# A change to a kernel

A Trainium2 kernel in Tile. Each change is traced through the code before it is run; then its result is given, and at the end why.

## The inputs

From the reference program:

~~~python
D_MODEL = 1024
BATCH = 1
SEQ = 512
DEPTH = 2
HEAD_DIM = 64
A_HEADS = 6
A_PATTERNS = ((128, 1), (512, 4), (2048, 16))
B_HEADS = 5
B_QK_DIM = 32
B_V_DIM = 64
C_HEADS = 5
C_Q_RANK = 192
C_KV_RANK = 128
C_NOPE_DIM = 64
C_ROPE_DIM = 32
C_V_DIM = 64
C_ROPE_THETA = 10000.0
ROPE_THETA = 500000.0
ROPE_FRACTION = 4
IN_COLS = (A_HEADS * HEAD_DIM, A_HEADS * HEAD_DIM, A_HEADS * HEAD_DIM,
           B_HEADS * 2 * B_QK_DIM, B_HEADS * 2 * B_QK_DIM, B_HEADS * B_V_DIM,
           C_Q_RANK, C_KV_RANK, C_ROPE_DIM)
IN_WIDTH = sum(IN_COLS)
MIX_WIDTH = A_HEADS * HEAD_DIM + B_HEADS * B_V_DIM + C_HEADS * C_V_DIM
N_EXPERTS = 16
CAPACITY_FACTOR = 2
EXPERT_FF = 1408
Q_BLOCK = 128
NORM_EPS = 1e-6
SUBLN_EPS = 1e-5
NEG_INF = -1e30
kernel_name = 'hybrid_dilated_diff_mla_ec_encoder'
_drawn_inputs = setup_inputs
def setup_inputs(seed: int = 0) -> dict:
    key = jax.random.key(seed)
    ks = jax.random.split(key, 24)
    f32 = jnp.float32
    def nrm(k, shape, fan_in):
        return jax.random.normal(k, shape, f32) * (fan_in ** -0.5)
    def gain(k, shape):
        return 1.0 + 0.02 * jax.random.normal(k, shape, f32)
    x = jax.random.normal(ks[0], (BATCH, SEQ, D_MODEL), f32)
    offsets = jax.random.randint(ks[1], (BATCH, 1), 0, 1024)
    positions = (jnp.arange(SEQ, dtype=jnp.int32)[None, :] + offsets).astype(jnp.int32)
    return {
        'x': x,
        'positions': positions,
        'attn_norm_g': gain(ks[2], (DEPTH, D_MODEL)),
        'w_in': nrm(ks[3], (DEPTH, D_MODEL, IN_WIDTH), D_MODEL),
        'lam_q1': 0.1 * jax.random.normal(ks[4], (DEPTH, B_QK_DIM), f32),
        'lam_k1': 0.1 * jax.random.normal(ks[5], (DEPTH, B_QK_DIM), f32),
        'lam_q2': 0.1 * jax.random.normal(ks[6], (DEPTH, B_QK_DIM), f32),
        'lam_k2': 0.1 * jax.random.normal(ks[7], (DEPTH, B_QK_DIM), f32),
        'diff_subln_g': gain(ks[8], (DEPTH, B_V_DIM)),
        'mla_q_norm_g': gain(ks[9], (DEPTH, C_Q_RANK)),
        'mla_w_uq': nrm(ks[10], (DEPTH, C_Q_RANK, C_HEADS * (C_NOPE_DIM + C_ROPE_DIM)), C_Q_RANK),
        'mla_kv_norm_g': gain(ks[11], (DEPTH, C_KV_RANK)),
        'mla_w_ukv': nrm(ks[12], (DEPTH, C_KV_RANK, C_HEADS * (C_NOPE_DIM + C_V_DIM)), C_KV_RANK),
        'dil_out_g': gain(ks[13], (DEPTH, A_HEADS * HEAD_DIM)),
        'mla_out_g': gain(ks[14], (DEPTH, C_HEADS * C_V_DIM)),
        'w_out': nrm(ks[15], (DEPTH, MIX_WIDTH, D_MODEL), MIX_WIDTH),
        'ffn_norm_g': gain(ks[16], (DEPTH, D_MODEL)),
        'w_router': nrm(ks[17], (DEPTH, D_MODEL, N_EXPERTS), D_MODEL),
        'w_gate': nrm(ks[18], (DEPTH, N_EXPERTS, D_MODEL, EXPERT_FF), D_MODEL),
        'w_up': nrm(ks[19], (DEPTH, N_EXPERTS, D_MODEL, EXPERT_FF), D_MODEL),
        'w_down': nrm(ks[20], (DEPTH, N_EXPERTS, EXPERT_FF, D_MODEL), EXPERT_FF),
        'final_norm_g': gain(ks[21], (D_MODEL,)),
    }
def setup_inputs(seed=0):
    import zlib
    import numpy as np
    out = dict(_drawn_inputs(seed))
    spreads = {}
    factors = {'lam_q1': 2.934,
     'lam_q2': 7.34,
     'lam_k2': 3.576,
     'diff_subln_g': 4.299,
     'mla_q_norm_g': 4.434,
     'mla_kv_norm_g': 2.698,
     'dil_out_g': 3.372,
     'mla_out_g': 3.927,
     'ffn_norm_g': 3.528,
     'final_norm_g': 2.776}
    for name, (base, spread) in spreads.items():
        noise = np.random.default_rng([zlib.crc32(name.encode()), seed]).standard_normal(out[name].shape)
        drawn = base * np.exp(spread * noise) if base else spread * noise
        out[name] = __import__('jax').numpy.asarray(drawn.astype(out[name].dtype))
    for name, factor in factors.items():
        out[name] = (out[name] * factor).astype(out[name].dtype)
    return out
~~~

## The kernel

This version passes the check below. Parts that the changes do not touch are left out, as marked.

~~~python
import math
from contextlib import ExitStack
import numpy as np
import concourse.bass as bass
import concourse.tile as tile
from concourse import mybir
from concourse.masks import make_identity
from concourse._compat import with_exitstack
F32 = mybir.dt.float32
F32R = mybir.dt.float32r
BF16 = mybir.dt.bfloat16
I32 = mybir.dt.int32
U32 = mybir.dt.uint32
AF = mybir.ActivationFunctionType
ALU = mybir.AluOpType
AX = mybir.AxisListType
PSUM = bass.MemoryType.PSUM
DRAM = bass.MemoryType.DRAM
P = 128
S = 512
D = 1024
L = 2
NT = S // P
KD = D // P
E = 16
FF = 1408
NJ = FF // P
# ... lines 28 to 34 stand in the diff
L_ON = "ppvvvvvv"
W_AT = [56, 58, 62, 63, 64, 65, 66, 67]
FILL = {65: 3, 66: 3, 67: 6, 68: 6, 69: 6, 70: 3, 71: 3, 72: 3, 73: 3, 74: 3, 75: 3, 76: 3}
SPLIT_IN = [2, 3, 2, 3] + [0, 2, 3] * 3 + [0] + [2, 3] * 4
LAG = 4
PART_ON = "vvvv"
START = [[6, 2, 2, 2, 4], [4, 0, 0, 0, 0]]
COPY_AT = (1, 7)
EARLY = [[(0, 1)], [(1, 1), (2, 1)], [(3, 1)], [(4, 1)], [(5, 1)], [(6, 1)], [(7, 1)], [], []]
FILL_AT = 2
END_ON = "avavav"
MARK_AT = 5
KEEP = (20, 21, 22, 23)
WARM_0 = ()
WARM_A = (256,)
# ... lines 50 to 67 stand in the diff
PB = 9
RB = 24
SA = 64 ** -0.5
SB = 32 ** -0.5
SC = 96 ** -0.5
BIG = 1.0e30
TWO_PI = 6.283185
INV_A = [1.0, 0.193922758102417, 0.03760603070259094, 0.00729266507551074, 0.001414213445968926,
         0.00027424818836152554, 5.3182957344688475e-05, 1.0313385246263351e-05]
INV_B = [1.0, 0.03760603070259094, 0.001414213445968926, 5.3182957344688475e-05]
INV_C = [1.0, 0.5623413324356079, 0.3162277638912201, 0.17782793939113617, 0.10000000149011612,
         0.05623412877321243, 0.03162277862429619, 0.017782794311642647, 0.009999999776482582,
         0.005623413249850273, 0.003162277862429619, 0.0017782794311642647, 0.0010000000474974513,
         0.000562341301701963, 0.0003162277862429619, 0.00017782794020604342]
SHUF_A = [i ^ 8 if i < 16 else i for i in range(32)]
SHUF_B = [i ^ 4 if i < 8 else i for i in range(32)]
SHUF_C = [i ^ 16 for i in range(32)]
PG_Q, PG_KV, PG_MIX, PG_LAM, PG_WR, PG_FFN, PG_N = 0, 2, 3, 11, 139, 267, 283
CN_INV, CN_MIXS, CN_MIXE, CN_BS, CN_REST, CN_TOK, CN_N = 0, 1, 17, 81, 86, 89, 93
ORDER = [6, 11, 7, 12, 8, 13, 9, 14, 10, 15, 0, 1, 2, 3, 4, 5]
def twelve_bits(v, n):
    out, rest = [], v
    for _ in range(n):
        m, e = math.frexp(rest)
        piece = math.ldexp(math.floor(m * 4096.0), e - 12)
        out.append(piece)
        rest -= piece
    return out
@with_exitstack
def body(ctx, tc, x_in, pos, w_in, w_uq, w_ukv, w_out, w_gate, w_up, w_down, gatt, gfin, params, consts, band, sel, out):
    nc = tc.nc
    cp = ctx.enter_context(tc.tile_pool(name="cp", bufs=1))
    ring = ctx.enter_context(tc.tile_pool(name="ring", bufs=1, reuse_waits="tile"))
    pp = ctx.enter_context(tc.tile_pool(name="pp", bufs=8, space=PSUM))
    dp = ctx.enter_context(tc.tile_pool(name="dp", bufs=1, space=DRAM))
    uid = [0]
    def nm(s):
        uid[0] += 1
        return f"{s}_{uid[0]}"
    def bank():
        return pp.tile([P, 512], F32, tag="ps", name=nm("ps"))
    state = {"extra": None}
    def slot(tag):
        return ring.tile([P, SLOT], F32, tag=tag, name=nm("slot"))
    def load(src):
        v = state["extra"]()
        tc.keep_in_program_order(nc.sync.dma_start(v, src))
        return v
    cn = cp.tile([P, CN_N], F32, name="cn")
    x = cp.tile([P, NT, D], F32, name="x")
    gcol = cp.tile([P, L, KD], F32, name="gcol")
# ... lines 119 to 133 left out
    def row_rstd(pool, ss, n, eps):
        v = pool.tile([P, 8], F32, tag="rr", bufs=RB, name=nm("v"))[:, :1]
        nc.vector.tensor_scalar(v, ss, 1.0 / n, eps, op0=ALU.mult, op1=ALU.add)
        return power(pool, v, 1)
    def make_angles(pool):
        iota_i = pool.tile([P, S], I32, tag="P", bufs=PB, name="iota_i")[:, :P]
# ... lines 140 to 143 left out
        w = [pool.tile([P, S], F32, tag="P", bufs=PB, name=f"tabw{i}").rearrange("p (a b) -> p a b", a=4) for i in range(2)]
# ... lines 145 to 159 left out
        def steps():
            yield tc.keep_in_program_order(V.tensor_copy(ang, pi))
            yield V.tensor_scalar(ang, ang, cn[:, CN_INV : CN_INV + 1], None, op0=ALU.mult)
            yield V.tensor_scalar(ah, ang, 4097.0, None, op0=ALU.mult)
# ... lines 164 to 166 left out
            yield V.tensor_scalar(f, ah, c[0], None, op0=ALU.mult)
            yield from frac(f)
            for part, piece in ((al, c[0]), (ah, c[1])):
                yield V.tensor_scalar(u, part, piece, None, op0=ALU.mult)
                yield from frac(u)
                yield V.tensor_add(f, f, u)
            yield V.tensor_scalar(ah, ah, c[2], None, op0=ALU.mult)
            yield V.scalar_tensor_tensor(ah, al, c[1], ah, op0=ALU.mult, op1=ALU.add)
# ... lines 175 to 180 left out
        def sines():
            got = []
            for src, tag in ((f, "w0"), (u, "w1")):
                wide = pool.tile([P, S], F32, tag=tag, name=f"wide_{tag}")
                nc.gpsimd.memset(wide, 0.0)
                for t in range(NT):
                    q = slice(32 * t, 32 * t + 32)
                    nc.scalar.activation(wide[q, t * P : (t + 1) * P], src[q], AF.Sin, scale=TWO_PI)
# ... lines 189 to 191 left out
    def make_tables(tabs, sl, cs, sn):
        for i in range(6):
            pt = bank()
            nc.tensor.matmul(pt, sl[:, i * P : (i + 1) * P], cs if i % 2 == 0 else sn, start=True, stop=True)
            q = slice(0, P) if i < 4 else slice(64, 96)
# ... lines 197 to 201 left out
    def attention(l, ap, wk, op):
# ... lines 203 to 216 left out
        for tag, bufs, size in (("P", PB, S), ("st", 4, 4 * S), ("lq", 3, 8), ("lp", 4, 8), ("pad", 1, PAD), *((f"pt{i}", 1, 4 * S) for i in range(4)), ("rr", RB, 8), ("w0", 2, S), ("w1", 2, S), ("w2", 2, S), ("w3", 2, S), ("a", 2, E)):
            for _ in range(bufs):
                wk.tile([P, size], F32, tag=tag, bufs=bufs, name=nm("lay"))
        rb = wk.tile([P, S], F32, tag="P", bufs=PB, name="rb")
        xh = op.tile([P, KD, S], F32R, tag="big", name="xh")
# ... lines 222 to 234 left out
        chunks = [(gi, cols, range(KD)) for gi, (_, _, parts) in enumerate(plan) for cols in parts]
        feature_major = len(chunks)
        chunks += [(gi, ((0, plan[gi][1]),), range(k, k + 2)) for gi in (5, 6) for k in range(0, KD, 2)]
        loaded = []
        def fetch():
            if len(loaded) < len(plan):
                c0, n, _ = plan[len(loaded)]
                v = slot(f"s{(len(loaded) + 2) % RING}")[:, : KD * n].rearrange("p (k f) -> p k f", k=KD)
# ... lines 243 to 260 left out
        def weigh(i):
            if i < len(chunks):
                gi, cols, ks = chunks[i]
                for a, m in cols:
                    v = loaded[gi][:, ks[0] : ks[-1] + 1, a : a + m]
                    g = gcol[:, l, ks[0] : ks[-1] + 1].unsqueeze(2).to_broadcast([P, len(ks), m])
                    tc.keep_in_program_order(nc.gpsimd.tensor_tensor(v, v, g, op=ALU.mult))
        def split(i):
            gi, cols, ks = chunks[i]
# ... lines 270 to 272 left out
            w = wk.tile([P, 2 * KD * P], F32R, tag=f"pt{SPLIT_IN[i]}", bufs=1, name=nm("w"))[:, : 2 * len(ks) * n].rearrange("p (c k f) -> p c k f", c=2, k=len(ks))
            o = 0
            for a, m in cols:
                src = loaded[gi][:, ks[0] : ks[-1] + 1, a : a + m]
                nc.scalar.copy(w[:, 0, :, o : o + m], src)
                nc.vector.tensor_tensor(w[:, 1, :, o : o + m], src, w[:, 0, :, o : o + m].bitcast(F32), op=ALU.subtract)
# ... lines 279 to 281 left out
        def turn_x(t):
            for h in range(2):
# ... lines 284 to 289 left out
                nc.vector.tensor_tensor(xl[h][:, :, t * P : (t + 1) * P], pv, hv.bitcast(F32), op=ALU.subtract)
        def row_norms():
# ... lines 292 to 298 left out
            nc.vector.tensor_scalar(v, ss, 1.0 / D, 1e-6, op0=ALU.mult, op1=ALU.add)
# ... lines 300 to 322 left out
        def get_lam():
# ... lines 324 to 329 left out
            nc.vector.tensor_scalar(neglam, neglam, lam_init, None, op0=ALU.subtract)
            tc.keep_in_program_order(nc.vector.tensor_mul(mixg, pg[:, PG_MIX : PG_MIX + 8], cn[:, CN_MIXS + 8 * l : CN_MIXS + 8 * l + 8]))
        def rope(ps, dst, lo, hi, cos, sin, scale, shuf):
            raw = wk.tile([P, S], F32, tag="w0", name=nm("raw"))
            nc.vector.scalar_tensor_tensor(raw[lo:hi], ps, scale, rb[lo:hi], op0=ALU.mult, op1=ALU.mult)
            sw = wk.tile([P, S], F32, tag="w1", name=nm("sw"))
            nc.vector.stream_shuffle(sw[lo:hi], raw[lo:hi], shuf)
            rc = wk.tile([P, S], F32, tag="w2", name=nm("rc"))
            nc.gpsimd.tensor_tensor(rc[lo:hi], raw[lo:hi], cos[lo:hi], op=ALU.mult)
            nc.vector.tensor_tensor(sw[lo:hi], sw[lo:hi], sin[lo:hi], op=ALU.mult)
            nc.vector.tensor_tensor(dst, rc[lo:hi], sw[lo:hi], op=ALU.add)
        cqn = [cqn2[:, 0], tab_c[0:64, 0], cqn2[:, 1]]
        neglam = cp.tile([P, 1], F32, tag="neglam", name=nm("neglam"))
        mixg = cp.tile([P, KD], F32, tag="mixg", name=nm("mixg"))
        sq, cqr = {}, {}
        tabs = []
        def post_c(i, m):
            def go(b):
                n = min(m, 64) if i == 1 else m
                sq[i] = wk.tile([P, S], F32, tag="P", bufs=PB, name=nm("sq"))
                cqr[i] = wk.tile([P, S], F32, tag="P", bufs=PB, name=nm("cqr"))
                nc.vector.tensor_tensor(cqr[i][:n], b[:n], rb[:n], op=ALU.mult)
                nc.scalar.activation(sq[i][:n], cqr[i][:n], AF.Square)
                if i == 1:
# ... lines 354 to 356 left out
                    nc.vector.tensor_tensor(krope[64:96, 1], roped, krope[64:96, 0].bitcast(F32), op=ALU.subtract)
            return go
        def c_sums():
            ps = bank()
            for t in range(NT):
                q = slice(t * P, (t + 1) * P)
# ... lines 363 to 366 left out
            nc.vector.tensor_scalar(v[:, 0:4], ps[:, 0:4], 1.0 / 192, 1e-6, op0=ALU.mult, op1=ALU.add)
            nc.vector.tensor_scalar(v[:, 4:8], ps[:, 4:8], 1.0 / 128, 1e-6, op0=ALU.mult, op1=ALU.add)
            sq["r"] = power(wk, v, 8)
        def c_scale():
            for i0, i1, parts in ((0, 4, ((0, P, PG_Q), (1, 64, PG_Q + 1))), (4, 8, ((2, P, PG_KV),))):
# ... lines 372 to 374 left out
                for i, n, g in parts:
                    nc.vector.scalar_tensor_tensor(cqn[i][:n], cqr[i][:n], pg[:n, g : g + 1], b[:n], op0=ALU.mult, op1=ALU.mult)
# ... lines 377 to 381 left out
        def halves(roped):
            hi = wk.tile([P, S], F32R, tag="P", bufs=PB, name=nm("hi"))
            lo = wk.tile([P, S], F32R, tag="P", bufs=PB, name=nm("lo"))
            nc.scalar.copy(hi, roped)
            nc.vector.tensor_tensor(lo, roped, hi.bitcast(F32), op=ALU.subtract)
            return hi.bitcast(F32), lo.bitcast(F32)
        def post_b(j):
            def go(b):
                roped = wk.tile([P, S], F32, tag="w3", name=nm("roped"))
                rope(b, roped, 0, P, tabs[2], tabs[3], cn[:, CN_BS + j : CN_BS + j + 1], SHUF_B)
                hi, lo = halves(roped)
                for r0, r1 in ((0, P),) if j != 2 else ((0, 64), (64, P)):
                    m0, m1 = 4 * j + r0 // 32, 4 * j + r1 // 32
                    for c, part in enumerate((hi, lo, hi, lo) if m0 < 10 else (hi, hi, lo, lo)):
                        nc.sync.dma_start(bst_d[l][32 * c : 32 * c + 32, m0:m1, :].rearrange("r m s -> m r s"), part[r0:r1])
            return go
        def post_a(j):
            def go(b):
                roped = wk.tile([P, S], F32, tag="w3", name=nm("roped"))
                rope(b, roped, 0, P, tabs[0], tabs[1], -SA if j < 3 else 1.0, SHUF_A)
                for c, part in enumerate(halves(roped)):
                    for i in range(2) if j > 2 else (c,):
                        h = 2 * (j % 3)
                        nc.sync.dma_start(ast_d[l][h : h + 2, 64 * i : 64 * i + 64, 0 if j < 3 else 1 + c, :], part)
# ... lines 406 to 428 left out
        def head_C(h):
            qk = []
            def prep(n):
                keep = {}
# ... lines 433 to 435 left out
                def up():
# ... lines 437 to 440 left out
                    keep["bq"], keep["k"] = bq, bk
                def out_q():
                    keep["q"] = q = wk.tile([P, S], F32, tag="w2", name=nm("q"))
                    nc.scalar.activation(q[0:96], keep["bq"][0:96], AF.Copy, scale=-SC)
                def hold_k():
                    kr = wk.tile([P, S], F32, tag="w3", name=nm("kr"))
                    nc.scalar.copy(kr[0:64], keep["k"][0:64])
                    keep["k"] = kr
                def out_k():
                    nc.scalar.copy(qk[0][0:64, 2], keep["k"][0:64])
                    nc.vector.tensor_tensor(qk[0][0:64, 3], keep["k"][0:64], qk[0][0:64, 2].bitcast(F32), op=ALU.subtract)
                V = nc.vector if n <= 0 else nc.gpsimd
                def turn_q():
                    keep["sw"] = sw = wk.tile([P, S], F32, tag="w1", name=nm("sw"))
                    nc.vector.stream_shuffle(sw[64:96], keep["q"][64:96], SHUF_C)
                    nc.gpsimd.tensor_tensor(keep["q"][64:96], keep["q"][64:96], tab_c[64:96, 0], op=ALU.mult)
                def mul_q():
                    V.tensor_tensor(keep["sw"][64:96], keep["sw"][64:96], tab_c[64:96, 1], op=ALU.mult)
                def add_q():
                    V.tensor_tensor(keep["q"][64:96], keep["q"][64:96], keep["sw"][64:96], op=ALU.add)
                def split_q():
                    nc.scalar.copy(qk[0][0:96, 0], keep["q"][0:96])
                    V.tensor_tensor(qk[0][0:96, 1], keep["q"][0:96], qk[0][0:96, 0].bitcast(F32), op=ALU.subtract)
# ... lines 464 to 482 left out
        def least(ps, mn, t):
            if t is None:
                nc.vector.tensor_reduce(mn, ps, axis=AX.X, op=ALU.min)
            else:
                o0 = 384 - t * P
                nc.vector.tensor_tensor_reduce(out=ps, in0=ps, in1=bandt[:, o0 : o0 + S], scale=1.0, scalar=3.0e38, op0=ALU.add, op1=ALU.min, accum_out=mn)
        def expo(ps, mn, lcol):
            e = wk.tile([P, S], F32, tag="P", bufs=PB, name=nm("P"))
            nc.scalar.activation(e, ps, AF.Exp, bias=mn, scale=-1.0, accum_out=lcol)
            return e
        def unit(n, score, masked, lcol, maps, keep):
# ... lines 494 to 503 left out
            def exps():
# ... lines 505 to 508 left out
                keep[n] = es[0]
            def mix():
                nc.vector.reciprocal(ls[1], ls[1])
                nc.vector.scalar_tensor_tensor(ls[1], ls[1], neglam, lcol, op0=ALU.mult, op1=ALU.mult)
                nc.vector.scalar_tensor_tensor(es[0], es[1], ls[1], es[0], op0=ALU.mult, op1=ALU.add)
# ... lines 514 to 517 left out
                at(n + 2, 4, mix)
        units = [(m, i, t) for m in range(8) for t in range(NT) for i in range(2)]
        ent, pairs = {}, {}
        def turn(n):
            m, i, t = units[n]
            e, pt = ent.pop(n), pairs[m][0][i]
            b = bank()
            for kc in range(NT):
                nc.tensor.transpose(b[:, kc * P : (kc + 1) * P], e[:, kc * P : (kc + 1) * P], ident)
            def evac():
                bv = b.rearrange("p (k s) -> p k s", k=NT)
                dv = pt[:, :, t * P : (t + 1) * P]
                if True:
                    nc.scalar.copy(dv, bv)
                else:
                    nc.vector.tensor_copy(dv, bv)
            at(n + LAG + 1, 1, evac)
        def values(m, s):
            pts, lp = pairs[m]
            o = bank()
            for kc in range(NT):
                for i in range(2):
                    nc.tensor.matmul(o[64 * i : 64 * i + 64], heads[2 * m + i][4][:, kc, :], pts[i][:, kc, :], start=(kc == 0), stop=(kc == NT - 1))
            keep = {}
            def copy():
                keep["o"] = oc = wk.tile([P, S], F32, tag="w3", name=nm("oc"))
                nc.scalar.copy(oc, o)
                keep["l"] = l2 = wk.tile([P, 8], F32, tag="lp", bufs=4, name=nm("l2"))
                nc.vector.tensor_mul(l2, lp, lp)
                nc.vector.tensor_mul(l2, l2, cn[:, CN_MIXE + 8 * m : CN_MIXE + 8 * m + 8])
            def back():
                keep["t"] = tk = bank()
                for t in range(NT):
                    nc.tensor.transpose(tk[:, t * P : (t + 1) * P], keep["o"][:, t * P : (t + 1) * P], ident)
            def square():
                keep["q"] = sq_ = wk.tile([P, S], F32, tag="w0", name=nm("sq"))
                nc.scalar.activation(sq_, keep["t"], AF.Square)
            def total():
                ss = wk.tile([P, 8], F32, tag="lp", bufs=4, name=nm("ss"))
                nc.vector.tensor_reduce(ss, keep["q"].rearrange("p (g c) -> p g c", c=64), axis=AX.X, op=ALU.add)
                nc.vector.scalar_tensor_tensor(ss, ss, 1.0 / 64, keep["l"], op0=ALU.mult, op1=ALU.add)
                keep["r"] = r = wk.tile([P, 8], F32, tag="lp", bufs=4, name=nm("r"))
                nc.gpsimd.tensor_tensor(r, ss, mhalf, op=ALU.pow)
            def scale():
                keep["y"] = y = wk.tile([P, S], F32, tag="w0", name=nm("y"))
                nc.vector.tensor_tensor(y.rearrange("p (g c) -> p g c", c=64), keep["t"].rearrange("p (g c) -> p g c", c=64), keep["r"].unsqueeze(2).to_broadcast([P, 8, 64]), op=ALU.mult)
            def forth():
                keep["b"] = b = bank()
                for t in range(NT):
                    nc.tensor.transpose(b[:, t * P : (t + 1) * P], keep["y"][:, t * P : (t + 1) * P], ident)
            def place():
                nc.scalar.activation(oh[:, m, :], keep["b"], AF.Copy, scale=mixg[:, m : m + 1])
                nc.vector.scalar_tensor_tensor(ol[m], keep["b"], mixg[:, m : m + 1], oh[:, m, :].bitcast(F32), op0=ALU.mult, op1=ALU.subtract)
            late = int(m < 7)
            for d, o_, fn in ((1, 2, copy), (2, 6, back), (3, 2, square), (4, 2, total), (6, 2, scale), (7 + late, 6, forth), (8 + late, 2, place)):
                at(s + d, o_, fn)
        for pos, h in enumerate(ORDER):
            first = 8 * (pos // 2)
            n = -3 if pos == 0 else max(8, first - 7) if h < 11 else 0 if pos == 3 else first - 6
            at(n, -1, lambda pos=pos, n=n: heads[pos][0](n))
        def start(n):
            m, i, t = units[n]
            if m not in pairs:
                pairs[m] = [wk.tile([P, NT, S], F32, tag=f"pt{2 * (m % 2) + j}", bufs=1, name=nm("pt")) for j in range(2)], wk.tile([P, 8], F32, tag="lq", bufs=3, name=nm("lq"))
            _, score, masked, maps, _ = heads[2 * m + i]
            unit(n, score, masked, pairs[m][1][:, 2 * t + i : 2 * t + i + 1], maps, ent)
        last = len(units)
        def step(n):
            if 0 <= n < last:
                start(n)
            if 0 <= n - LAG < last:
                at(n, 4, lambda n=n: turn(n - LAG))
                if units[n - LAG][1:] == (1, NT - 1):
                    at(n + 2, 6, lambda n=n: values(units[n - LAG][0], n + 2))
            while events.get(n):
                events[n].sort(key=lambda q: q[:2])
                events[n].pop(0)[2]()
            events.pop(n, None)
        hooks = {4: c_sums, 5: get_lam, 6: c_scale, 7: c_values}
        hooks.update({i: lambda i=i: step(i - feature_major) for i in range(8, feature_major)})
        pump(100)
        held = []
        for i in range(len(chunks)):
            w, m = ready
            if i < feature_major:
                b = bank()
                passes = ((0, lambda k: xh[:, k, :]), (0, lambda k: xl[k // 4][:, k % 4, :]), (1, lambda k: xh[:, k, :]))
                order = [(j, k) for j in range(3) for k in range(KD)] if i == 0 else [(j, k) for k in range(KD) for j in range(3)]
                for n, (j, k) in enumerate(order):
                    nc.tensor.matmul(b[:m], w[:, passes[j][0], k, :m], passes[j][1](k), start=(n == 0), stop=(n == 3 * KD - 1))
            else:
                ks = chunks[i][2]
                if ks[0] == 0:
                    acc = [bank() for _ in range(NT)]
                for kk, k in enumerate(ks):
                    for t in range(NT):
                        q = slice(t * P, (t + 1) * P)
                        for j, (c, xs) in enumerate(((0, xh[:, k, q]), (1, xh[:, k, q]), (0, xl[k // 4][:, k % 4, q]))):
                            nc.tensor.matmul(acc[t][:, :m], xs, w[:, c, kk, :], start=(k == 0 and j == 0), stop=(k == KD - 1 and j == 2))
                    if kk == 0:
                        step(i - feature_major)
            if i + 1 < len(chunks):
                ready = split(i + 1)
            if i == 2:
                tab_ab = wk.tile([P, 4, S], F32, tag="pt1", bufs=1, name="tab_ab")
                tabs += [tab_ab[:, 0], tab_ab[:, 1], tab_ab[:, 2], tab_ab[:, 3], tab_c[:, 0], tab_c[:, 1]]
                if l == 0:
                    make_tables(tabs, *sines())
                else:
                    for q in range(6):
                        rows = slice(0, P) if q < 4 else slice(64, 96)
                        nc.scalar.dma_start(tabs[q][rows], tab_d[q, rows])
            if i < feature_major:
                held.append((posts[i], b))
                if i == 1:
                    spread(rstd)
                if i > 0:
                    for fn, b in held:
                        fn(b)
                    held = []
            elif ks[-1] == KD - 1:
                dst = vB if chunks[i][0] == 5 else vA
                for t in range(NT):
                    nc.scalar.activation(dst[:, t, :], acc[t][:, :m], AF.Copy, scale=rstd[:, t : t + 1])
            if i in hooks:
                hooks[i]()
        oh = op.tile([P, KD, S], F32R, tag="big", name="oh")
        raw, wh, wl = {}, {}, {}
        def fetch_out(k0, k1, v, queue=nc.sync):
            for j in range(2):
                h, step_ = ORDER[2 * k0 + j], ORDER[2 * k0 + 2 + j] - ORDER[2 * k0 + j] if k1 > k0 + 1 else 1
                src = w_out[l].rearrange("(h r) d -> r h d", r=64)[:, h : h + (k1 - k0 - 1) * step_ + 1 : step_, :]
                queue.dma_start(v[64 * j : 64 * j + 64], src)
            for k in range(k0, k1):
                raw[k] = v[:, k - k0, :]
        va = slot("s0")[:, : 3 * D].rearrange("p (k f) -> p k f", k=3)
        vb = slot("s1")[:, : 3 * D].rearrange("p (k f) -> p k f", k=3)
        fetch_out(0, 3, va)
        fetch_out(3, 5, vb[:, 0:2])
        fetch_out(5, 6, vb[:, 2:3])
        vc = ring.tile([P, 6, S], F32R, tag="s2", name=nm("ol"))
        ol = [vc[:, m, :] for m in range(6)]
        def cut(v):
            return [v[:, h * S : h * S + S] for h in range(2)]
        def split_w(k):
            if k % 2 == 0:
                lo = wk.tile([P, 2, D], F32R, tag="st", bufs=4, name=nm("wl"))
                wl.update({k + i: lo[:, i] for i in range(2)})
            if k < 2:
                wh[k] = [wk.tile([P, S], F32R, tag=f"w{k + 1}", name=nm("wh")) for h in range(2)]
            if k in (2, 4):
                hi = wk.tile([P, 2, D], F32R, tag=f"pt{k // 2 - 1}", bufs=1, name=nm("wh"))
                wh.update({k + i: cut(hi[:, i]) for i in range(2)})
            if k == 6:
                hi = ring.tile([P, 3, D], F32R, tag="s1", name=nm("wh"))
                wh.update({k + i: cut(hi[:, i]) for i in range(2)})
                ol.extend(cut(hi[:, 2]))
            for src, hi, lo in zip(cut(raw[k]), wh[k], cut(wl[k])):
                if H_ON[k] == "a":
                    nc.scalar.copy(hi, src)
                else:
                    nc.vector.tensor_copy(hi, src)
                (nc.gpsimd if L_ON[k] == "p" else nc.vector).tensor_tensor(lo, src, hi.bitcast(F32), op=ALU.subtract)
            if k == 2:
                fetch_out(6, 8, slot("s0")[:, : 2 * D].rearrange("p (k f) -> p k f", k=2), nc.gpsimd)
        for k in range(KD):
            at(W_AT[k], 7, lambda k=k: split_w(k))
        blocks = {}
        def product(t, k, parts="abc"):
            if t not in blocks:
                blocks[t] = [0, bank(), bank()]
            q = slice(t * P, (t + 1) * P)
            hi, lo = oh[:, k, q], ol[k][:, q]
            for part in parts:
                o, w = {"a": (hi, cut(wl[k])), "b": (hi, wh[k]), "c": (lo, wh[k])}[part]
                i = blocks[t][0]
                blocks[t][0] += 1
                for h in range(2):
                    nc.tensor.matmul(blocks[t][1 + h], o, w[h], start=(i == 0), stop=(i == 3 * KD - 1))
            if blocks[t][0] == 3 * KD:
                residual(t)
        def residual(t):
            for h in range(2):
                xv = x[:, t, h * 512 : h * 512 + 512]
                nc.vector.tensor_tensor(xv, blocks[t][1 + h], xv, op=ALU.add)
        work = order_out()
        n = len(chunks) - feature_major
        while n < last or any(k >= n for k in events):
            for _ in range(FILL.get(n, 0)):
                if work[0][1] != KD - 1:
                    product(*work.pop(0))
            step(n)
            n += 1
        return product, work
    for l in range(L):
        with ExitStack() as es:
            ap = es.enter_context(tc.tile_pool(name=f"at{l}", bufs=1, reuse_waits="tile"))
            wk = es.enter_context(tc.tile_pool(name=f"wk{l}", bufs=2, reuse_waits="tile"))
            op = es.enter_context(tc.tile_pool(name=f"op{l}", bufs=1, side="right", reuse_waits="tile"))
            product, work = attention(l, ap, wk, op)
            spots = {}
            def spot(tag, shape, n, name, dtype=F32):
                if tag not in spots or spots[tag][1] + n > spots[tag][2]:
                    size = 2048 if tag == "pt3" else S
                    spots[tag] = [wk.tile([P, size], F32, tag=tag, **({"bufs": 1} if tag == "pt3" else {}), name=nm(name)), 0, size]
                v, o, _ = spots[tag]
                spots[tag][1] += n
                v = v[: shape[0], o : o + n]
                if dtype != F32:
                    v = v.bitcast(dtype)
                return v if len(shape) == 2 else v.rearrange("p (a b) -> p a b", a=shape[1])
            pg = cp.tile([P, 144], F32, tag="pgf", name=nm("pgf"))
            nc.gpsimd.dma_start(pg, params[l, :, PG_WR : PG_WR + 144])
            gf = pg[:, 128:136]
            wr = pg[:, 0:128].rearrange("p (k e) -> p k e", k=KD)
            tc.keep_in_program_order(nc.vector.tensor_tensor(wr, wr, gf.unsqueeze(2).to_broadcast([P, KD, E]), op=ALU.mult))
            gates = cp.tile([P, 8], F32, tag="gates", name=nm("gates"))
            rstds = cp.tile([P, NT], F32, tag="rstds", name=nm("rstds"))
            a_all = cp.tile([P, NT, E], F32, tag="a_all", name=nm("a_all"))
            code = cp.tile([P, NT, E], F32, tag="code", name=nm("code"))
            size = [P * len(g) + (CAP if i == 1 else 0) for i, g in enumerate(GROUPS)]
            aff, spare = [], []
            for i, n in enumerate(size):
                aff.append(spot("w0", [E, n], n, "aff"))
# ... lines 742 to 748 left out
            parts = [spot("pt3", [P, P], P, "part") for _ in range(2)]
# ... lines 750 to 761 left out
            def stats(t):
                v, r = rr(), rstds[:, t : t + 1]
                nc.vector.tensor_add(v, ss[t][:, 0:1], ss[t][:, 1:2])
                nc.vector.tensor_scalar(v, v, 1.0 / D, 1e-6, op0=ALU.mult, op1=ALU.add)
                nc.gpsimd.tensor_tensor(r, v, mhalf[:, :1], op=ALU.pow)
                rs[t] = r
            def logits(t, h):
# ... lines 769 to 775 left out
                def go():
# ... lines 777 to 781 left out
                    if h == 1:
                        part = parts[t % 2]
                        (nc.scalar.copy if PART_ON[t] == "a" else nc.vector.tensor_copy)(part, pl[t][:, E : E + P])
                        nc.tensor.matmul(pl[t][:, :E], part, fold, start=True, stop=True)
                return go
            def choose(t):
# ... lines 788 to 792 left out
                nc.scalar.activation(a, pl[t][:, :E], AF.Exp, bias=mx, scale=rs[t], accum_out=asum)
                nc.vector.reciprocal(asum, asum)
                nc.vector.tensor_scalar(a, a, asum, None, op0=ALU.mult)
# ... lines 796 to 802 left out
            def warm(widths, part=None):
# ... lines 804 to 806 left out
                if part is not None:
                    nc.tensor.matmul(b[:8, 0:8], part, part, start=True, stop=True)
# ... lines 809 to 823 left out
            def add_up(t):
                go.pop((t, 0))()
                go.pop((t, 1))()
                go[t] = choose(t)
            def settle(t):
                go.pop(t)()
# ... lines 830 to 841 left out
            due = []
            for i, (t, k, part) in enumerate(work):
                while due and due[0][0] <= i:
                    for fn in due.pop(0)[2]:
                        fn()
                product(t, k, part)
                if all(q[0] != t for q in work[i + 1 :]):
                    squares(t)
                    if t < NT - 1:
                        due += [(i + 1 + d, t, fns) for d, fns in zip(AFTER[t], (a0, a1, a2)[t])]
                        due.sort(key=lambda q: q[:2])
            t = NT - 1
            warm(WARM_0)
            turn_x(t, 0)
            turn_x(t, 1)
            for _, _, fns in due:
                for fn in fns:
                    fn()
            warm(WARM_A)
            stats(t)
            add_up(t)
            settle(t)
            warm(WARM_C)
            best(2)
            low = wk.tile([P, 8], F32, tag="rr", bufs=RB, name=nm("low"))[:E, :1]
            nc.vector.tensor_max(vals[2], vals[2], va)
            nc.vector.tensor_reduce(low, vals[2], axis=AX.X, op=ALU.min)
            b = bank()
            nc.tensor.transpose(b[:, :E], low.to_broadcast([E, P]), ident[:E, :E])
            wide = xTs[2].rearrange("p k s -> p (k s)")
            mask = wide[:, P : 2 * P].bitcast(BF16)[:, :P].rearrange("p (t c e) -> p t c e", t=NT, c=2)
            for c, op in enumerate((ALU.is_gt, ALU.is_equal)):
                nc.vector.tensor_tensor(mask[:, :, c, :], a_all, b[:, :E].unsqueeze(1).to_broadcast([P, NT, E]), op=op)
            b = bank()
            rank = b[:, :P].rearrange("p (t c e) -> p t c e", t=NT, c=2)
            flat = mask.rearrange("p t c e -> p t (c e)")
            nc.tensor.matmul(b[:, :P].rearrange("p (t q) -> p t q", t=NT), tri, flat, start=True, stop=False)
            for t in range(NT - 1):
                n = NT - 1 - t
                nc.tensor.matmul(b[:, P - 32 * n : P].rearrange("p (t q) -> p t q", t=n), every, flat[:, t : t + 1, :].to_broadcast([P, n, 32]), start=False, stop=False)
            for t in range(NT):
                nc.tensor.matmul(rank[:, :, 1, :], every, mask[:, t : t + 1, 0, :].to_broadcast([P, NT, E]), start=False, stop=(t == NT - 1))
            both = wide[:, :P].rearrange("p (t c e) -> p t c e", t=NT, c=2)
            nc.vector.scalar_tensor_tensor(both, rank, 1.0, mask, op0=ALU.add, op1=ALU.mult)
            nc.vector.tensor_tensor(code, both[:, :, 0, :], both[:, :, 1, :], op=ALU.add)
        with tc.tile_pool(name=f"fx{l}", bufs=1, reuse_waits="tile") as fx, tc.tile_pool(name=f"fw{l}", bufs=2, side="right", reuse_waits="tile") as fw:
            hold = {"n": 0, "rest": []}
            def wide():
# ... lines 890 to 903 stand in the diff
                hold["rest"].append(v[:, FF : 2 * FF])
                return v[:, :FF]
            state["extra"] = extra
            def chosen(dst, p, t0, t1):
                n = t1 - t0
                nc.vector.tensor_tensor(
                    dst[:, t0:t1].rearrange("p t (e s) -> p t e s", e=2),
                    iota[:, 1:65].unsqueeze(1).unsqueeze(1).to_broadcast([P, n, 2, CAP]),
                    code[:, t0:t1, 2 * p : 2 * p + 2].unsqueeze(3).to_broadcast([P, n, 2, CAP]),
                    op=ALU.is_equal,
                )
            def places(p):
                at_ = fw.tile([P, D], F32, tag="xy", bufs=1, name=nm("at"))[:, :S].rearrange("p (t s) -> p t s", t=NT)
                for t in range(NT):
                    for i in range(2):
                        e = 2 * p + i
                        nc.vector.tensor_scalar(at_[:, t, CAP * i : CAP * i + CAP], iota[:, 1:65], code[:, t, e : e + 1], rstds[:, t : t + 1], op0=ALU.is_equal, op1=ALU.mult)
                return at_
            before = [x[:, t, :] for t in range(NT)]
            def keep_x():
                for t in range(NT):
                    v = xslot(KEEP[t])[:, :D]
                    nc.scalar.copy(v, x[:, t, :])
                    before[t] = v
            def fill(at_, xe, k0, n, pin=False):
                b = bank()
                for k in range(n):
                    c = (k0 + k) * P
                    for t in range(NT):
                        made = nc.tensor.matmul(b[:, k * P : (k + 1) * P], before[t][:, c : c + P], at_[:, t], start=(t == 0), stop=(t == NT - 1))
                        if pin:
                            tc.keep_in_program_order(made)
                nc.vector.tensor_tensor(xe[:, k0 : k0 + n, :], b[:, : n * P].rearrange("p (k s) -> p k s", k=n), gf[:, k0 : k0 + n].unsqueeze(2).to_broadcast([P, n, P]), op=ALU.mult)
            def marks(p):
                oh = fw.tile([P, S], F32R, tag="oh", bufs=1, name=nm("oh"))
                o3 = oh.rearrange("p (t s) -> p t s", t=NT)
                chosen(o3, p, 0, NT)
                b, g = bank(), bank()
                for t in range(NT):
                    nc.tensor.matmul(g[:, 0:2], o3[:, t].bitcast(F32), a_all[:, t, 2 * p : 2 * p + 2], start=(t == 0), stop=(t == NT - 1))
                for t in range(NT):
                    nc.tensor.transpose(b[:, t * P : (t + 1) * P], o3[:, t].bitcast(F32), ident)
                for i in range(2):
                    nc.vector.tensor_copy(gates[64 * i : 64 * i + 64, p : p + 1], g[64 * i : 64 * i + 64, i : i + 1])
                nc.vector.tensor_copy(oh, b)
                return oh
            def gathered():
                return fw.tile([P, KD, P], F32, tag="xe", bufs=1, name=nm("xe"))
            def scatter(oh, y):
                for t in range(NT):
                    for h in range(2):
                        b = bank()
                        nc.tensor.matmul(b, oh[:, t * P : (t + 1) * P].bitcast(F32), y[:, h * 512 : h * 512 + 512], start=True, stop=True)
# ... lines 957 to 967 left out
            for p in range(8):
# ... lines 969 to 971 left out
                for w in (w_gate, w_up):
                    bs = [bank() for _ in cuts]
                    acc.append(bs)
                    for k in range(KD):
                        ws = [load(w[l, 2 * p + i, k * P : (k + 1) * P, :]) for i in range(2)]
                        for b, (q0, qn) in zip(bs, cuts):
                            for i in range(2):
                                nc.tensor.matmul(b[64 * i : 64 * i + 64, : qn * NJ], xe[:, k, 64 * i : 64 * i + 64], ws[i][:, q0 * NJ : (q0 + qn) * NJ], start=(k == 0), stop=(k == KD - 1))
# ... lines 980 to 989 left out
                        if w is w_gate and k == MARK_AT:
                            oh = marks(p)
                hx = wide()
                hh, hT = hx[:, :FF].rearrange("p (j q) -> p j q", j=NJ), hx[:, FF:].rearrange("p (j s) -> p j s", j=NJ)
                for g, u, (q0, qn) in zip(acc[0], acc[1], cuts):
                    hv = hh[:, :, q0 : q0 + qn].rearrange("p j q -> p q j")
                    nc.scalar.activation(hv, g[:, : qn * NJ].rearrange("p (q j) -> p q j", j=NJ), AF.Silu)
                    nc.vector.tensor_tensor(hv, u[:, : qn * NJ].rearrange("p (q j) -> p q j", j=NJ), hv, op=ALU.mult)
# ... lines 998 to 1008 left out
                for lo in range(0, NJ * D, FF):
                    hi = lo + FF
                    if p < 7 and lo // FF == FILL_AT:
                        fill(xg, nxt, 4, 4)
                    if p == 0 and (2, lo // FF) == COPY_AT:
                        keep_x()
                    ws = [load(w_down[l, 2 * p + i].rearrange("(p j) d -> p (j d)", j=NJ)[:, lo:hi]) for i in range(2)]
                    e = lo
                    while e < hi:
                        j, h = e // D, e % D // 512
                        z = min(hi, (e // 512 + 1) * 512)
                        for i in range(2):
                            nc.tensor.matmul(bs[h][64 * i : 64 * i + 64, e % 512 : e % 512 + z - e], hT[:, j, 64 * i : 64 * i + 64], ws[i][:, e - lo : z - lo], start=(j == 0), stop=(j == NJ - 1))
                        e = z
                    if ahead and lo > 0:
                        take_x(*ahead.pop(0))
                if p < 7:
                    y = fw.tile([P, D], F32, tag="xy", bufs=1, name=nm("y"))
                    for h in range(2):
                        nc.scalar.activation(y[:, h * 512 : h * 512 + 512], bs[h], AF.Copy, scale=gates[:, p : p + 1])
                    pending = oh, y
                    xe = nxt
            hx = wide()
            yh, yl = hx[:, 0:D].bitcast(F32R), hx[:, D : 2 * D].bitcast(F32R)
            for h in range(2):
                q = slice(h * 512, h * 512 + 512)
                nc.scalar.activation(yh[:, q], bs[h], AF.Copy, scale=gates[:, 7:8])
                nc.vector.scalar_tensor_tensor(yl[:, q], bs[h], gates[:, 7:8], yh[:, q].bitcast(F32), op0=ALU.mult, op1=ALU.subtract)
            def put(t, h):
# ... lines 1038 to 1040 left out
                for part in (yh, yl):
                    nc.tensor.matmul(whole[t, h], oh[:, t * P : (t + 1) * P], part[:, h * 512 : h * 512 + 512], start=(alone and part is yh), stop=(part is yl))
# ... lines 1043 to 1051 left out
            else:
# ... lines 1053 to 1057 left out
                def total(t, h):
# ... lines 1059 to 1061 left out
                    nc.scalar.activation(outs[t][:, h * 512 : h * 512 + 512], whole[t, h], AF.Square, scale=D ** -0.5, accum_out=rs[:, h, t : t + 1])
# ... lines 1063 to 1065 left out
                def scale_out(t):
                    for h in range(2):
                        q = slice(h * 512, h * 512 + 512)
                        nc.vector.scalar_tensor_tensor(outs[t][:, q], whole[t, h], rs[:, 3, t : t + 1], gt[:, q], op0=ALU.mult, op1=ALU.mult)
# ... lines 1070 to 1109 left out
def lay_out(inputs):
# ... lines 1111 to 1114 left out
    got["gatt"] = np.ascontiguousarray(a["attn_norm_g"].reshape(L, KD, P).transpose(2, 0, 1))
    got["gfin"] = a["final_norm_g"].reshape(1, D)
    params = np.zeros((L, P, PG_N), np.float32)
    for l in range(L):
# ... lines 1119 to 1127 left out
        q[:, PG_WR : PG_WR + 128] = a["w_router"][l].reshape(KD, P, E).transpose(1, 0, 2).reshape(P, KD * E)
# ... lines 1129 to 1146 left out
~~~

## The check

Each version is built for the chip and then run in the instruction-level simulator with its race detector on. The run must end, and the outputs must be finite and agree with the reference within bounds. A version can fail by a data race, a semaphore race, a deadlock, NaN or inf, wrong values, a read of memory that it has not written, or a refusal by the build. The simulator fills memory that was never written with NaN and refuses most reads of bytes that still belong to an earlier tile. Tile gives a tile its slot at its first write; tiles of one tag take their slots in the order in which the code first writes them, while other ready work may be reordered; a deadlock over slots is found when the kernel is built.

## Change 1, to the kernel above

~~~diff
--- before.py
+++ after.py
@@ -28,7 +28,7 @@
 CAP = 64
 SLOT = 3072
 RING = 3
-SEQ = [1, 2, 0, 3, 4, 9, 7, 8, "s0", 5, 6, 19, *range(10, 16), 18, 16, 17, "s2", "hx", 23, 20, 22, 21, "s1"]
+SEQ = [[1, 2, 0, 3, 4, 9, 7, 8, "s0", 5, 6, 19, *range(10, 16), 18, 16, 17, "s2", "hx", 23, 20, 22, 21, "s1"]] * 2
 PAD = 168
 AFTER = [[2, 5, 8, 10], [3, 7, 11, 13], [1, 3, 6, 9]]
 H_ON = "vvaaaaaa"
@@ -50,18 +50,16 @@
 WARM_C = (512, 512, 512)
 WARM_P = (512,)
 WARM_B = {4: 512, 6: 512}
-BOTH = "aaaaaaaa2222222233333333"
+BOTH = "111aaaaaaa11-a11122222233333333"
 def order_out():
-    work = []
-    for k in range(KD):
-        work += [(t, k, "a") for t in range(3)] + [(0, k, "b"), (0, k, "c")]
-        if k == KD - 2:
-            work += [(1, q, part) for q in range(KD - 1) for part in "bc"]
-    work += [(1, KD - 1, "b"), (1, KD - 1, "c")]
-    ks = {"2": [4, 5, 2, 3, 0, 1, 6, 7], "3": [4, 5, 2, 3, 0, 1, 6, 7], "a": [4, 5, 6, 7, 0, 1, 2, 3]}
+    work = [(t, k, part) for k in range(KD - 1) for t, part in ((0, "a"), (1, "a"), (2, "a"), (0, "b"), (0, "c"))]
+    ks = {"1": [0, 1, 2, 3, 4, 5, 6, 7], "2": [4, 5, 2, 3, 0, 1, 6, 7], "3": [4, 5, 2, 3, 0, 1, 6, 7], "a": [4, 5, 6, 0, 1, 2, 3, 7]}
     for c in BOTH:
-        k = ks[c].pop(0)
-        work += [(3, k, "a")] if c == "a" else [(int(c), k, "b"), (int(c), k, "c")]
+        if c == "-":
+            work += [(t, KD - 1, part) for t, part in ((0, "a"), (1, "a"), (2, "a"), (0, "b"), (0, "c"))]
+        else:
+            k = ks[c].pop(0)
+            work += [(3, k, "a")] if c == "a" else [(int(c), k, "b"), (int(c), k, "c")]
     return work
 XT_ACT = ((3, 0), (3, 1))
 GROUPS = ((0, 1), (2,), (3,))
@@ -890,14 +888,14 @@
                 return fw.tile([P, 2 * FF], F32, tag="hx", bufs=1, name=nm("hx"))
             def xslot(i):
                 return fx.tile([P, FF], F32, tag=f"x{i}", name=nm("xslot"))
-            first_x = {i: xslot(i) for i in sorted(q for q in SEQ if isinstance(q, int))}
+            first_x = {i: xslot(i) for i in sorted(q for q in SEQ[l] if isinstance(q, int))}
             def extra():
                 if hold["rest"]:
                     return hold["rest"].pop()
                 n = hold["n"]
                 hold["n"] += 1
-                again = [q for q in SEQ if q != "hx" and q not in KEEP]
-                which = SEQ[n] if n < len(SEQ) else again[(n - len(SEQ)) % len(again)]
+                again = [q for q in SEQ[l] if q != "hx" and q not in KEEP]
+                which = SEQ[l][n] if n < len(SEQ[l]) else again[(n - len(SEQ[l])) % len(again)]
                 if isinstance(which, int):
                     return first_x.pop(which) if which in first_x else xslot(which)
                 v = wide() if which == "hx" else slot(which)
~~~

### Trace

1. Hunks in order.
 - `SEQ` becomes a list of two references to one 27-entry list.
 - `BOTH` and `order_out` are rewritten. They set the order of `product(t, k, part)`, and so when `blocks[0..3]` take PSUM banks from tag "ps" (`bufs=8`).
 - `first_x` is built from `SEQ[l]`, which touches tags x{i} in pool fx.
 - `extra` indexes `SEQ[l]`, which touches the same x tags, ring tags s0 to s2, and hx.
 - `FILL`, `LAG`, `W_AT`, `bank()` and `product` are unchanged.

2. SEQ: does either layer draw a different slot sequence? `SEQ = [[...]] * 2` gives `SEQ[0]` and `SEQ[1]` the same list, and the printed lines never mutate it. `len(SEQ[l])` replaces `len(SEQ)` at both places, so the comparison and the offset stay those of the inner list. `l` comes from `for l in range(L)` with L = 2, so indices 0 and 1 exist. `extra` is called through `state["extra"]()` within the same trip of `l`. The `isinstance(q, int)` filter runs over the inner list. Nothing moves here; a use of SEQ in left-out lines cannot be seen.

3. New `work`, first part: `for k in range(KD - 1)` gives k = 0..6 with five items each: (0,k,a), (1,k,a), (2,k,a), (0,k,b), (0,k,c). That is 35 items, indices 0 to 34.
 Then BOTH, "111": ks["1"] gives 0, 1, 2, each with b and c, so six items at indices 35 to 40. The "a" run starts at index 41 with (3,4,a), followed by (3,5,a), (3,6,a), (3,0,a) at 42 to 44, then (3,1,a), (3,2,a), (3,3,a). After that come "11" and then "-", which puts in the first items with k = 7.

4. Are items complete per t? Letters in `"111aaaaaaa11-a11122222233333333"`: ones 3 + 2 + 3 = 8; a's 7 + 1 = 8; dash 1. The tail after "-a" reads 111, 222222, 33333333, so twos appear to number six and threes eight.
 Block 0: 24 items. Block 1: 8 a + 16 = 24. Block 3: 8 + 16 = 24. Block 2: 8 a + 12 = 20, lacking (2,6,b), (2,6,c), (2,7,b), (2,7,c).
 `if blocks[t][0] == 3 * KD: residual(t)` would then never fire for t = 2, while `all(q[0] != t ...)` still calls `squares(2)`. Rows 256 to 383 of x would lack the attention output. This is a candidate that is met only if the kernel builds.

5. Which items are popped inside attention? The loop starts at n = len(chunks) - feature_major = 8 (two groups of four chunks) and runs while `n < last or any(k >= n for k in events)`, with last = 64. FILL pops before `step(n)`. Cumulative pops: 65:3, 66:6, 67:12, 68:18, 69:24, 70:27, 71:30, 72:33, 73:36, 74:39, 75:42, 76:45.
 The guard `if work[0][1] != KD - 1` stops only k = 7, and none of the first 45 items has k = 7. So at n = 75 indices 39, 40, 41 go: (1,2,b), (1,2,c), (3,4,a). At n = 76: (3,5,a), (3,6,a), (3,0,a).
 In the old order the first 45 items were 35 of tiles 0 to 2 followed by (1,q,b/c) items, none with t = 3. So block 3 was first opened after attention's step loop.

6. What does (3,4,a) need as operands? `oh[:, 4]` and `wl[4]`. `split_w(4)` runs at W_AT[4] = 64, and `place` for m = 4 is long past. Those operands are ready, so the order of k is sound. For the last k in the fill, k = 6: `place` for m = 6. values(6) is entered at n where n - 4 = 55, so n = 59; it runs at step 61 with s = 61; late = 1, so `place` is at 61 + 9 = 70. Items with k = 6 are indices 30 to 34 and 43, popped from n = 71. Good. `split_w(6)` at 66 and the later loads are unaffected.

7. Banks at n = 75. `blocks[t] = [0, bank(), bank()]` takes two banks per t. Blocks 0, 1 and 2 hold six. They are opened at n = 65 by indices 0, 1, 2, and each stays live until its last matmul and `residual(t)`. All three still owe k = 7 items: the "-" entry gives (0,7,·), (1,7,a), (2,7,a). Item (3,4,a) opens block 3 and writes both of its banks, for h = 0 and 1. That makes eight live banks, the whole of `bufs=8`.

8. Is any other bank wanted afterwards, before a block can be released? Unit 63 is (7, 1, 3). `units[n - LAG][1:] == (1, NT - 1)` holds at n = 67 and schedules values(7) at 69 with s = 69. With late = int(7 < 7) = 0: copy 70, back 71, square 72, total 73, scale 75, forth 76, place 77.
 `back` takes a bank at 71, and `scale` at step 75 reads it last. Block 3's second bank can therefore wait on that release, and `scale` depends only on tk, `keep["r"]` and w0. That wait closes by itself.

9. Then `forth` at step 76: `keep["b"] = b = bank()`, first written by the four transposes of `keep["y"]`. In code order it comes after block 3's banks, and tiles of one tag are first written in code order, so it cannot overtake them. It is the ninth tile while blocks 0 to 3 own all eight slots.
 What frees one? Block 0 needs (0,7,·), which reads `oh[:, 7, q]`. That is written only by `place` for m = 7: `nc.scalar.activation(oh[:, m, :], keep["b"], ...)`. It reads the bank that `forth` cannot get. Block 1 needs (1,7,a), block 2 (2,7,a), block 3 (3,7,a), all with `oh[:, 7]`. So forth(7) waits for a block's release, the release waits for k = 7 matmuls, those wait for place(7), and place(7) waits for forth(7). The cycle closes.

10. Does an escape exist? Were block 2 never to receive its last items (step 4), it still gets (2,7,a) as an accessor, so its release also follows `place`. The guard on k = 7 does not stop t = 3 items. In the old order forth(7) had six held banks plus two free. The cycle arises in layer 0 already and does not depend on scheduling of ready work.

11. Other places: all `start=(i == 0)` flags remain per block, and each block's first item is an "a" part. Block 3's ks["a"] order 4,5,6,0,1,2,3,7 is a permutation. No new race is likely, since Tile adds the waits for these tiles.

12. Weighing: the slot cycle on "ps" at steps 75 to 76 is certain from printed lines and is found at build, before any value is computed. The six twos would matter only behind it. The forecast is a deadlock over PSUM slots.

Verdict before the run: it deadlocks (chance of passing: 4 in 100).

### Result

The version deadlocked.

~~~text
DeadlockException: Deadlock detected!
Tile pgf_2051_8900 (needed by I-8901, InstDMACopy from kernel.py::728) is waiting for a slot of tag 'pgf' of pool 'cp' (bufs=1); all of that tag's slots are held by pgf_719_2888.
Tile ps_718_2881 (needed by I-2882, InstMatmult from kernel.py::565) is waiting for a slot of tag 'ps' of pool 'pp' (bufs=8); all of that tag's slots are held by ps_693_2708, ps_694_2709, ps_695_2712, ps_696_2713, ps_697_2716, ps_698_2717, ps_715_2869, ps_716_2870.
If the tiles on a line above must be live at the same time, raise bufs= for their tag or give some of them another tag.
  line 1141, in kernel: with tile.TileContext(nc) as tc:
~~~

## Trying a fix

Step 9 found this: ps_718_2881 is forth(7)'s bank, ps_715_2869 and ps_716_2870 are block 3's, the other six blocks 0 to 2's; pgf_2051_8900 only queues behind. Tile 3 must open after all 45 fill items. Step 4's missing twos are mended too.

~~~diff
--- before.py
+++ after.py
@@ -51,5 +51,5 @@
 WARM_P = (512,)
 WARM_B = {4: 512, 6: 512}
-BOTH = "111aaaaaaa11-a11122222233333333"
+BOTH = "11111aaaaaaa-a1112222222233333333"
 def order_out():
     work = [(t, k, part) for k in range(KD - 1) for t, part in ((0, "a"), (1, "a"), (2, "a"), (0, "b"), (0, "c"))]
~~~

The 35 opening items and five ones make exactly 45, so the fill never opens block 3 and forth(7) keeps a bank. The items from the dash through tile 1 stay as changed, and eight twos complete block 2 at 24. New risk: block 3 opens before block 0 closes, filling all eight banks, and a left-out line may want one in between. The printed router work follows block 0's release, so passing looks likely. Chance of passing: 77 in 100.

The patched version passed the check.

The run confirms that the mended string builds and passes; it was not run on a chip. The patch cures the slot cycle, keeping the change's split around the dash. It gives up the tile-3 products among the 45 fill items, moving four products of tile 1 ahead of them. No run tested the two added twos alone, so the harm from six remains unproven. No other printed place needs mending.

## Why change 1 failed

The rule is that tiles of one tag are first written in code order and a slot frees only after its last access, so a new accumulator that itself waits for the chain that feeds the held ones may take the last banks only after that chain has its own. The order of first writes comes from the stated check. Before the change, the 45 items popped in the loop held no t = 3 item, which left two banks free for `forth`.

On a chip. The build stops while the instructions are being ordered, so no program exists and nothing reaches a chip.

The trace in hindsight. The forecast was right. Steps 7 to 9 decided it, and they hold. Two side counts are false. Step 1: "27-entry list"; it has 28 entries. Step 6: "popped from n = 71"; 30 items are popped through 71, so index 30 goes at 72, still after `place` of m = 6 at 70. The second fault of step 4, six twos leaving block 2 at 20 of 24 items, follows from the printed string but was not run to a value. The patched version has eight twos and lacks it. The result bears step 8 out: the bank of `back` was released, since block 3 holds two.

To carry over. When accumulation work is reordered, find the step at which each new accumulator takes its banks. Add up the banks held until their last matmul, and check that the chain producing that last operand can still get one.
